# One hybrid layer step: two recurrent mixers, RMS norms, gated feed-forward

A Trainium2 kernel in Tile, and a series of changes to it. Each change is traced through the code, then its result is given.

The kernel splits 1056 tokens into three blocks b and runs every large matrix product as a list of units, each a chain of TensorE matmuls into a PSUM bank followed by an evacuation. Activations and weights are split into a high and a low float32r part; weight tiles pass through two `raw` slots and five `whi`/`wlo` slots, paced by `t_split`. Norms, gates, the two kinds of mixer and the weight splits are Python generators, and `hook()` advances them between matmuls so that their instructions are interleaved with the units. `finish(key)` forces a generator to its end before the unit that needs its result. Dependencies between engines and the reuse of slots are tracked per tile, in the order in which the code issues the accesses.

## The inputs

The reference program's inputs, by name, type and shape:

~~~text
x_prompt: float32 [1, 1024, 1024]
x_sample: float32 [8, 4, 1024]
state_conv: float32 [1, 8, 3, 1024]
state_mlstm_C: float32 [1, 8, 4, 128, 128]
state_mlstm_n: float32 [1, 8, 4, 128]
state_mlstm_m: float32 [1, 8, 4]
state_hgrn_S: float32 [1, 8, 4, 128, 128]
norm_mix: float32 [1, 1024]
w_in: float32 [1, 1024, 4104]
b_in: float32 [1, 4104]
conv_w: float32 [1, 4, 1024]
conv_b: float32 [1, 1024]
mlstm_norm: float32 [1, 512]
hgrn_lb_logits: float32 [2, 512]
hgrn_norm: float32 [1, 512]
w_out: float32 [1, 1024, 1024]
norm_ffn: float32 [1, 1024]
w_gate: float32 [1, 1024, 2816]
w_up: float32 [1, 1024, 2816]
w_down: float32 [1, 2816, 1024]
norm_final: float32 [1024]
~~~

## The kernel

This version passes the check below. Parts that the changes do not touch are left out, as marked.

~~~python
from contextlib import ExitStack
import numpy as np
import concourse.bass as bass
import concourse.tile as tile
from concourse import mybir
from concourse._compat import with_exitstack
F32 = mybir.dt.float32
F32R = mybir.dt.float32r
U8 = mybir.dt.uint8
AF = mybir.ActivationFunctionType
OP = mybir.AluOpType
D = 1024
T = 1056
KT = D // 128
BL = [288, 384, 384]
OFF = [0, 288, 672]
NPR = [256, 384, 384]
NCH = [2, 3, 3]
C0 = [0, 2, 5]
NB = 3
H = 4
SEQS = 8
DS = 4
NFT = 22
CHUNKS = [(0, 2), (2, 4), (6, 4), (10, 4), (14, 4), (18, 4)]
EPS = 1e-6
QS = 128 ** -0.5
LEVELS = [1, 2, 4, 8]
V_G1, V_G2, V_GF, V_BIN, V_BG, V_CW, V_CB, V_MN, V_HN, V_LB, NV = 0, 8, 16, 24, 56, 57, 89, 97, 101, 105, 113
@with_exitstack
def hybrid_step(ctx: ExitStack, tc: tile.TileContext, i, o):
    nc = tc.nc
    ctx.enter_context(tc.manual_schedule())
    cn = ctx.enter_context(tc.tile_pool(name="cn", bufs=1))
    act = ctx.enter_context(tc.tile_pool(name="act", bufs=1))
    wp = ctx.enter_context(tc.tile_pool(name="wp", bufs=1))
    psum = ctx.enter_context(tc.tile_pool(name="psum", bufs=1, space=bass.MemoryType.PSUM))
    dram = ctx.enter_context(tc.tile_pool(name="dram", bufs=1, space=bass.MemoryType.DRAM))
    def bank(tag="mx"):
        return psum.tile([128, 512], F32, tag=tag, name=tag, bufs={"mm": 3, "mx": 4, "so": 1}[tag])
# ... lines 41 to 43 left out
    def start(gen, key, wait=1):
        active.append([gen, key, wait])
    def hook():
        for e in list(active):
            e[2] -= 1
            if e[2] > 0:
                continue
            try:
                e[2] = next(e[0]) or 1
            except StopIteration:
                active.remove(e)
                done.add(e[1])
    def finish(key):
        while key not in done:
            hook()
    NW, NRAW = 5, 2
    raws, his, los = {}, {}, {}
    def load(t):
        raws[t] = wp.tile([128, 1024], F32, tag="raw", name="raw", bufs=NRAW)
        tiles[t](raws[t])
    def split(t, pool):
        while t not in raws or (t and t - 1 not in his):
            yield 1
        hi = his[t] = wp.tile([128, 1024], F32R, tag="whi", name="whi", bufs=NW)
        lo = los[t] = wp.tile([128, 1024], F32R, tag="wlo", name="wlo", bufs=NW)
        n, raw = tile_n[t], raws[t]
        for c in range(0, n, 512):
            if c:
                yield 2
            s = slice(c, c + 512)
            nc.scalar.activation(hi[:, s], raw[:, s], AF.Copy)
            (nc.gpsimd if pool else nc.vector).tensor_tensor(lo[:, s], raw[:, s], hi[:, s].bitcast(F32), op=OP.subtract)
        if t + NRAW < len(tiles):
            load(t + NRAW)
    tile_n = {}
    def wtile(src, n=1024):
        def f(raw):
            nc.sync.dma_start(raw[:, :n], src)
        tiles.append(f)
        tile_n[len(tiles) - 1] = n
        return len(tiles) - 1
    def wdtile(f0, nf, mp):
        src = i["wd"].rearrange("(f p) d -> p f d", p=128)[:, f0:f0 + nf, mp * 256:(mp + 1) * 256]
        def f(raw):
            nc.sync.dma_start(raw[:, :nf * 256].rearrange("p (f c) -> p f c", c=256), src)
        tiles.append(f)
        tile_n[len(tiles) - 1] = nf * 256
        return len(tiles) - 1
    def unit(t, rhs, nk, b, evac, stride=128, coff=0, post=None, tag="mm"):
        units.append(dict(t=t, rhs=rhs, nk=nk, b=b, evac=evac, stride=stride, coff=coff, post=post, tag=tag))
    def emit_unit(u):
        t, n = u["t"], BL[u["b"]]
        ps = bank(u["tag"])
        rh, rl = u["rhs"]()
        hi, lo = his[t], los[t]
        nk = u["nk"]
        for k in range(nk):
# ... lines 101 to 104 left out
            nc.tensor.matmul(ps[:, :n], wl, rh[:, k, :], start=False, stop=(k == nk - 1))
            if k % 2 and k < nk - 1:
                hook()
        u["evac"](ps)
        if u["post"]:
            u["post"]()
        hook()
    vec = cn.tile([128, NV], F32, name="vec")
    cst = cn.tile([128, 360], F32, name="cst")
    msk = cn.tile([128, 64], U8, name="msk")
    mxt = [None] * NB
    for b_ in range(NB):
        mxt[b_] = act.tile([128, KT, BL[b_]], F32, name=f"mx{b_}")
    def load_x(b):
        for m in range(0, KT, 2):
            nc.sync.dma_start(mxt[b][:, m:m + 2], i["xT"][:, m:m + 2, OFF[b]:OFF[b] + BL[b]])
    load_x(0)
    nc.scalar.dma_start(vec, i["vec"])
    ident, maskneg, seqm, mneg4 = cst[:, 0:128], cst[:, 128:256], cst[:, 256:264], cst[:, 264:296]
    mk = {1: msk[:, 0:16], 2: msk[:, 16:32], 4: msk[:, 32:48], 8: msk[:, 48:64]}
    nc.scalar.preload_act_table_set("sqrt_and_others")
    onesq = cn.tile([128, 128], F32, name="onesq")
    nc.vector.memset(onesq, 1.0)
    ones = onesq[:, 0:1]
    epsc = cn.tile([128, 1], F32, name="epsc")
    nc.vector.memset(epsc, EPS)
    mhalf = cn.tile([128, 3], F32, name="mhalf")
    nc.vector.memset(mhalf, -0.5)
    def col(j):
        return vec[:, j:j + 1]
    hh, hl = [None] * NB, [None] * NB
    def ntile(tag="nt"):
        if tag in ("raw", "W"):
            return mp.tile([128, 387], F32, tag=tag, name=tag, bufs=2 if tag == "raw" else 1)
        if tag == "fa":
            return fpool[0].tile([128, 384], F32, tag=tag, name=tag, bufs=2)
        return cn.tile([128, 384], F32, tag=tag, name=tag, bufs=1 if tag == "na" else 2)
    def norm_acc(x, b, m, accs, new, add=nc.vector):
        if m == 0:
            accs[b] = dst = new()
        else:
            dst = ntile()
        n = BL[b]
        nc.scalar.activation(dst[:, :n], x[:, m, :], AF.Square)
        if m:
            add.tensor_tensor(accs[b][:, :n], accs[b][:, :n], dst[:, :n], op=OP.add)
    def norm_rstd(b, acc, w=(2, 3)):
        n = BL[b]
        yield w[0]
        pc = bank()
        parts = [(t, min(128, n - 128 * t)) for t in range(3)]
        for t, c in parts:
            nc.tensor.matmul(pc[:c, t:t + 1], acc[:, 128 * t:128 * t + c], ones, start=True, stop=True)
        rs = cn.tile([128, 4], F32, tag="nrs", name="nrs", bufs=2)
        for c, t0, t1 in [(128, 0, 3)] if n == 384 else [(128, 0, 2), (32, 2, 3)]:
            nc.vector.tensor_scalar(rs[:c, t0:t1], pc[:c, t0:t1], 1.0 / D, EPS, op0=OP.mult, op1=OP.add)
            nc.gpsimd.tensor_tensor(rs[:c, t0:t1], rs[:c, t0:t1], mhalf[:c, t0:t1], op=OP.pow)
        yield w[1]
        pb = bank()
        for t, c in parts:
            nc.tensor.transpose(pb[:, 128 * t:128 * t + c], rs[:c, t:t + 1].to_broadcast([c, 128]), ident[:c, :c])
        return pb
    def norm_gen(x, b, acc, vg, w=(2, 3), pb=None, lo_dve=(0, 4)):
        if pb is None:
            pb = yield from norm_rstd(b, acc, w)
        n = BL[b]
        hh[b] = act.tile([128, KT, n], F32R, tag=f"hh{b}", name=f"hh{b}")
        hl[b] = act.tile([128, KT, n], F32R, tag=f"hl{b}", name=f"hl{b}")
        for m in range(KT):
            t = ntile()
            nc.vector.scalar_tensor_tensor(t[:, :n], x[:, m, :], col(vg + m), pb[:, :n], op0=OP.mult, op1=OP.mult)
            nc.scalar.activation(hh[b][:, m, :], t[:, :n], AF.Copy)
            (nc.vector if m in lo_dve else nc.gpsimd).tensor_tensor(hl[b][:, m, :], t[:, :n],
                                                                    hh[b][:, m, :].bitcast(F32), op=OP.subtract)
            if m % 2:
                yield 1
    p1 = ExitStack()
    mp = p1.enter_context(tc.tile_pool(name="mixp", bufs=1))
    def tl(tag, n=384, bufs=2, dt=F32, p=128):
        return mp.tile([p, n], dt, tag=tag, name=tag, bufs=bufs)
    b3 = cn.tile([128, 8], F32, name="b3")
    nbf = cn.tile([128, 4], F32, name="nbf")
    lbt = cn.tile([128, 8], F32, name="lbt")
    omlb = cn.tile([128, 4], F32, name="omlb")
    lb = cn.tile([128, 4], F32, name="lb")
    def vec_consts():
        nc.vector.tensor_tensor(b3, vec[:, V_BIN:V_BIN + 8], vec[:, V_CW + 24:V_CW + 32], op=OP.mult)
        nc.vector.tensor_tensor(b3, b3, vec[:, V_CB:V_CB + 8], op=OP.add)
        nc.vector.tensor_scalar_mul(nbf, vec[:, V_BIN + 20:V_BIN + 24], -1.0)
        l0, l1 = vec[:, V_LB:V_LB + 4], vec[:, V_LB + 4:V_LB + 8]
        nc.vector.tensor_tensor(lb, l0, l1, op=OP.max)
        nc.vector.tensor_tensor(lbt[:, 0:4], l0, lb, op=OP.subtract)
        nc.vector.tensor_tensor(lbt[:, 4:8], l1, lb, op=OP.subtract)
        nc.scalar.activation(lbt, lbt, AF.Exp)
        nc.vector.tensor_tensor(lbt[:, 4:8], lbt[:, 0:4], lbt[:, 4:8], op=OP.add)
        nc.vector.reciprocal(lbt[:, 4:8], lbt[:, 4:8])
        nc.vector.tensor_tensor(lb, lbt[:, 0:4], lbt[:, 4:8], op=OP.mult)
        nc.vector.tensor_scalar(omlb, lb, -1.0, 1.0, op0=OP.mult, op1=OP.add)
    mcar = cn.tile([4, 1], F32, name="mcar")
    cols = cn.tile([128, 8, 3, 4], F32, name="cols")
    scol = cn.tile([128, 3], F32, name="scol")
    m0s = cn.tile([4, 8], F32, name="m0s")
    d_bc = dram.tile([4, 2, 1056], F32, name="d_bc")
    d_sc = dram.tile([3, 4, 32], F32, name="d_sc")
    nc.vector.memset(mcar, 0.0)
    def gates_evac(b):
        def ev(ps):
            start(gates(ps, b), ("g", b), 1)
            active[-1][2] = next(active[-1][0])
        return ev
    def gates(ps, b):
        n, npr, ncb = BL[b], NPR[b], NCH[b]
        o0, c0 = OFF[b], C0[b]
        lo, hi = slice(0, 4), slice(32, 36)
        A, B, Cc = (mp.tile([36, 384], F32, tag=x, name=x) for x in ("gA", "gB", "gC"))
        me = mp.tile([4, 385], F32, tag="gm", name="gm")
        ig, f, lf, a = A[lo, :n], A[hi, :n], B[lo, :n], B[hi, :n]
        nc.scalar.activation(ig, ps[lo, :n], AF.Identity, bias=vec[lo, V_BG:V_BG + 1])
        nc.scalar.activation(f, ps[hi, :n], AF.Identity, bias=vec[hi, V_BG:V_BG + 1])
        yield 1
        nc.scalar.activation(a, f, AF.Abs)
        nc.scalar.activation(a, a, AF.Exp, scale=-1.0)
        nc.scalar.activation(a, a, AF.Ln, bias=1.0)
        nc.vector.scalar_tensor_tensor(lf, f, 0.0, a, op0=OP.min, op1=OP.subtract)
        nc.vector.tensor_copy(me[:, 0:1], mcar)
        m = me[:, 1:1 + npr]
        Fr = Cc[lo, :npr]
        for c in range(0, npr, 128):
            nc.vector.tensor_tensor_scan(Fr[:, c:c + 128], ones[0:4, 0:1].to_broadcast([4, 128]), lf[:, c:c + 128], 0.0,
                                         op0=OP.mult, op1=OP.add)
        nc.vector.tensor_tensor_scan(m, lf[:, :npr], ig[:, :npr], mcar, op0=OP.add, op1=OP.max)
        if b == 0:
            gates_sample(ig, lf)
        nc.vector.tensor_copy(mcar, m[:, npr - 1:npr])
        g, ng, em, wi, wl = A[lo, :npr], Cc[lo, :npr], B[hi, :npr], B[lo, :npr], A[hi, :npr]
        def c3(x):
            return x.rearrange("p (c t) -> p c t", t=128)
        nc.vector.tensor_tensor(g, ig[:, :npr], Fr, op=OP.subtract)
        nc.vector.tensor_tensor(ng, Fr, m, op=OP.subtract)
        nc.scalar.activation(em, m, AF.Exp, scale=-2.0)
        m0 = c3(me[:, 0:npr])[:, :, 0:1].to_broadcast([4, ncb, 128])
        nc.vector.tensor_tensor(c3(wi), c3(ng), m0, op=OP.add)
        nc.scalar.activation(wi, wi, AF.Exp)
        nc.vector.tensor_tensor(c3(wl), c3(g), c3(ng)[:, :, 127:128].to_broadcast([4, ncb, 128]), op=OP.add)
        nc.scalar.activation(wl, wl, AF.Exp)
        nc.sync.dma_start(d_bc[:, 0, o0:o0 + npr], ng)
        nc.sync.dma_start(d_bc[:, 1, o0:o0 + npr], wi)
        load_bc(0, b)
        yield 8 if b == 0 else 5
        p0, p1_ = bank(), bank()
        for c in range(ncb):
            s = slice(c * 128, c * 128 + 128)
            nc.tensor.transpose(p0[:, c * 4:c * 4 + 4], A[lo, s], ident[lo, lo])
            nc.tensor.transpose(p1_[:, c * 8:c * 8 + 4], B[hi, s], ident[hi, hi])
            nc.tensor.transpose(p1_[:, c * 8 + 4:c * 8 + 8], A[hi, s], ident[hi, hi])
        nc.vector.tensor_copy(cols[:, c0:c0 + ncb, 0, :], p0[:, :ncb * 4].rearrange("p (c h) -> p c h", h=4))
        nc.vector.tensor_copy(cols[:, c0:c0 + ncb, 1:3, :].rearrange("p c j h -> p c (j h)"),
                              p1_[:, :ncb * 8].rearrange("p (c h) -> p c h", h=8))
        if b == 2:
            nc.sync.dma_start(o["mp"], mcar)
    def gates_sample(ig, lf):
        def t5(name):
            return mp.tile([4, 40], F32, tag=name, name=name)
        def v5(x):
            return x.rearrange("p (s t) -> p s t", t=5)
        def s4(x):
            return x[:, 256:288].rearrange("p (s t) -> p s t", t=4)
# ... lines 272 to 276 left out
        nc.vector.tensor_copy(v5(ige)[:, :, 1:5], s4(ig))
        nc.vector.tensor_copy(v5(ige)[:, :, 0:1], m0s[:, :, None])
        nc.vector.tensor_tensor_scan(Fe, rm, lfe, 0.0, op0=OP.mult, op1=OP.add)
        nc.vector.tensor_tensor_scan(me, lfe, ige, 0.0, op0=OP.add, op1=OP.max)
        r = mp.tile([4, 5, 8, 4], F32, tag="srow", name="srow")
        F4, m4 = v5(Fe)[:, :, 1:5], v5(me)[:, :, 1:5]
        g, em, wl, ng, wi = (r[:, j] for j in range(5))
        nc.vector.tensor_tensor(g, s4(ig), F4, op=OP.subtract)
        nc.vector.tensor_tensor(ng, F4, m4, op=OP.subtract)
        nc.scalar.activation(em, m4, AF.Exp, scale=-2.0)
        nc.vector.tensor_tensor(wi, ng, m0s[:, :, None].to_broadcast([4, 8, 4]), op=OP.add)
        nc.scalar.activation(wi, wi, AF.Exp)
        nc.vector.tensor_tensor(wl, g, ng[:, :, 3:4].to_broadcast([4, 8, 4]), op=OP.add)
        nc.scalar.activation(wl, wl, AF.Exp)
        mo = mp.tile([4, 8], F32, tag="mso", name="mso")
        nc.vector.tensor_copy(mo[:, :, None], m4[:, :, 3:4])
        nc.sync.dma_start(o["ms"], mo)
        nc.sync.dma_start(d_sc.rearrange("j h t -> h j t"), r[:, 0:3].rearrange("p j s t -> p j (s t)"))
        nc.sync.dma_start(d_bc[:, 0, 256:288], ng.rearrange("p s t -> p (s t)"))
        nc.sync.dma_start(d_bc[:, 1, 256:288], wi.rearrange("p s t -> p (s t)"))
        for j in range(3):
            nc.sync.dma_start(scol[:, j:j + 1], d_sc[j].rearrange("h t -> (h t)")[:, None])
    def bc_row(row, n):
        return bass.AP(tensor=row.tensor, offset=row.offset, ap=[[0, 128], [1, n]])
    S = {}
    cvo = cn.tile([128, 8, 27], F32, name="cvo")
    hist = cn.tile([128, 8, 3], F32, name="hist")
    hS = cn.tile([128, 8, 24], F32, name="hS")
    nc.vector.memset(hist, 0.0)
    ss_ = {n_: cn.tile([128, 4, 32], F32, name=n_) for n_ in ("sq", "sk", "sv", "so")}
    def conv_evac(kind, h, b):
        j = h if kind == "q" else 4 + h
        def ev(ps):
            n, npr = BL[b], NPR[b]
            raw = mp.tile([128, 387], F32, tag="raw", name="raw", bufs=2)
            acc = tl("c" + kind, 384, 1 if kind == "q" else 2)
            S[kind, h, b] = acc
            nc.vector.tensor_copy(raw[:, 0:3], hist[:, j, :])
            nc.scalar.activation(raw[:, 3:3 + npr], ps[:, :npr], AF.Identity, bias=col(V_BIN + j))
            nc.scalar.activation(acc[:, :n], ps[:, :n], AF.Identity, bias=b3[:, j:j + 1], scale=col(V_CW + 24 + j))
            if b < 2:
                nc.vector.tensor_copy(hist[:, j, :], raw[:, npr:npr + 3])
            else:
                nc.vector.tensor_copy(cvo[:, j, 0:3], raw[:, npr:npr + 3])
            if b == 0:
                rs = mp.tile([128, 8, 7], F32, tag="rs", name="rs", bufs=1)
                nc.vector.tensor_copy(rs[:, :, 0:3], hS[:, j, :].rearrange("p (s t) -> p s t", t=3))
                nc.scalar.activation(rs[:, :, 3:7], ps[:, 256:288].rearrange("p (s t) -> p s t", t=4),
                                     AF.Identity, bias=col(V_BIN + j))
                nc.vector.tensor_copy(cvo[:, j, 3:27].rearrange("p (s t) -> p s t", t=3), rs[:, :, 4:7])
            for tp in range(3):
                w = col(V_CW + 8 * tp + j)
                nc.vector.scalar_tensor_tensor(acc[:, :npr], raw[:, tp:tp + npr], w, acc[:, :npr],
                                               op0=OP.mult, op1=OP.add)
                if b == 0:
                    a4 = acc[:, 256:288].rearrange("p (s t) -> p s t", t=4)
                    nc.vector.scalar_tensor_tensor(a4, rs[:, :, tp:tp + 4], w, a4, op0=OP.mult, op1=OP.add)
            nc.scalar.activation(raw[:, :n], acc[:, :n], AF.Sigmoid)
            nc.vector.tensor_tensor(acc[:, :n], acc[:, :n], raw[:, :n], op=OP.mult)
            if b == 0:
                nc.gpsimd.tensor_copy(ss_["s" + kind][:, h, :], acc[:, 256:288])
        return ev
    def act_evac(name, tag, func, bj, h, b, bufs=1, silu=False):
        def ev(ps):
            n = BL[b]
            t = tl(tag, 384, bufs)
            S[name, h, b] = t
            nc.scalar.activation(t[:, :n], ps[:, :n], func, bias=col(bj))
            if silu:
                nc.vector.scalar_tensor_tensor(t[:, :n], ps[:, :n], col(bj), t[:, :n], op0=OP.add, op1=OP.mult)
            if b == 0 and name in ("v", "o"):
                nc.gpsimd.tensor_copy(ss_["s" + name][:, h, :], t[:, 256:288])
        return ev
    Cst = {}
    cpo = o["Cp"]
    npo = cn.tile([128, 4], F32, name="npo")
    def load_bc(h, b):
        ng, wi = tl("ngb", 384, 1), tl("wib", 388, 2)
        S["ng", h, b], S["wi", h, b] = ng, wi
        n = NPR[b]
        nc.sync.dma_start(ng[:, :n], bc_row(d_bc[h, 0, OFF[b]:OFF[b] + n], n))
        nc.sync.dma_start(wi[:, :n], bc_row(d_bc[h, 1, OFF[b]:OFF[b] + n], n))
    def norm_cols(s, sqs, nch, d2=None, p=128):
        if d2 is None:
            nc.vector.tensor_scalar(s[:p, :nch], sqs[:p, :nch], 1.0 / 128, EPS, op0=OP.mult, op1=OP.add)
        else:
            nc.vector.tensor_scalar_mul(d2[:p, :nch], d2[:p, :nch], EPS)
            nc.vector.scalar_tensor_tensor(s[:p, :nch], sqs[:p, :nch], 1.0 / 128, d2[:p, :nch],
                                           op0=OP.mult, op1=OP.add)
        nc.gpsimd.tensor_tensor(s[:p, :nch], s[:p, :nch], mhalf[:p, :nch], op=OP.pow)
    def mix_a(h, b):
# ... lines 368 to 371 left out
        W = mp.tile([128, 387], F32, tag="W", name="W", bufs=1)
# ... lines 373 to 392 left out
        vt = mp.tile([128, 3, 130], F32, tag="vt", name="vt", bufs=1)
# ... lines 394 to 401 left out
        C = mp.tile([128, 3, 130], F32, tag="C", name="C", bufs=2)
# ... lines 403 to 428 left out
        sm = mp.tile([128, 3, 4], F32, tag="sm", name="sm", bufs=2)
# ... lines 430 to 449 left out
    PB = cn.tile([128, 128], F32, name="PB")
    ktm = cn.tile([128, 4, 128], F32, name="ktm")
    for z in (PB, ktm):
        nc.gpsimd.memset(z, 0.0)
    def sample_core(h_off, w, vnorm, st_in, decay, out_state, n_io, d2, k_scale):
        qS, kS, vS, oS = (ss_[x] for x in ("sq", "sk", "sv", "so"))
        sts = {}
        def fetch(s):
            st = mp.tile([128, 4, 130], F32, tag="st", name="st", bufs=2)
            sts[s] = st
            nc.sync.dma_start(st[:, :, 0:128], st_in[s].rearrange("h k v -> k h v"))
# ... lines 461 to 478 left out
        def prep(s):
            st = sts[s]
            vm = vms[s] = mp.tile([128, 130], F32, tag="svm", name="svm", bufs=2)
            qz = qzs[s] = mp.tile([128, 4, 32], F32, tag="qz", name="qz", bufs=2)
            nc.gpsimd.memset(qz, 0.0)
            nc.gpsimd.tensor_copy(qz[:, :, 4 * s:4 * s + 4], qS[:, :, 4 * s:4 * s + 4])
            nc.vector.tensor_scalar_mul(vm[:, 0:w], vt[:, 0:w], seqm[:, s:s + 1])
            if w == 129:
                nc.gpsimd.tensor_copy(st[:, :, 128:129], n_io[0][:, 4 * s:4 * s + 4, None])
# ... lines 488 to 513 left out
        sm = mp.tile([128, 3, 4], F32, tag="sm", name="sm", bufs=2)
# ... lines 515 to 529 left out
    def sample_a():
# ... lines 531 to 545 left out
        W = tl("sW", 32, 1)
# ... lines 547 to 556 left out
    ATs = [cn.tile([128, 3, 128], F32, name=f"AT{j}") for j in range(2)]
# ... lines 558 to 560 left out
    gS = cn.tile([128, 4, 8], F32, name="gS")
    Sst = {}
    def f_evac(h, b):
        def ev(ps):
            n = BL[b]
            f, k = tl("ngb", 384, 1), tl("ck", 384, 2)
            S["f", h, b], S["kb", h, b] = f, k
            nc.scalar.activation(f[:, :n], ps[:, :n], AF.Sigmoid, bias=col(V_BIN + 20 + h))
            nc.scalar.activation(k[:, :n], ps[:, :n], AF.Sigmoid, bias=nbf[:, h:h + 1], scale=-1.0)
            nc.vector.tensor_scalar(f[:, :n], f[:, :n], omlb[:, h:h + 1], lb[:, h:h + 1], op0=OP.mult, op1=OP.add)
            nc.vector.tensor_scalar_mul(k[:, :n], k[:, :n], omlb[:, h:h + 1])
        return ev
    def mix_b(h, b):
        ncb, npr, n = NCH[b], NPR[b], BL[b]
        q, f, k = S["qb", h, b], S["f", h, b], S["kb", h, b]
        AT = ATs[atn[0] % 2]
# ... lines 577 to 580 left out
        def prod(ps, a, c_, lo=0):
            for c in range(ncb):
                s = slice(c * 128, c * 128 + 128)
                nc.tensor.matmul(ps[:, s], a[:, s], c_[:, s], start=True, stop=True)
            if lo:
                nc.tensor.matmul(ps[32 * h:32 * h + 32, 256:288], a[:, 256:288], c_[:, 256:288], start=True, stop=True,
                                 tile_position=(0, 32 * h))
        def quads(fn):
            for j in range(4):
                fn(slice(32 * j, 32 * j + 32))
# ... lines 591 to 594 left out
        def dg(js):
            nc.vector.tensor_tensor(AT[js, :ncb, js], ps[js, :npr].rearrange("p (c t) -> p c t", t=128)[:, :, js],
                                    ident[js, None, js].to_broadcast([32, ncb, 32]), op=OP.mult)
# ... lines 598 to 619 left out
            def v2(x, m=nn, l=lv):
                return x[:, :m].rearrange("p (n two l) -> p n two l", two=2, l=l)
# ... lines 622 to 631 left out
                def ext(js):
                    src = pc[js, :, js].rearrange("p c (n two l) -> p c n two l", two=2, l=lv)[:, :, :, 1, :]
                    dst = AT[js, :ncb, js].rearrange("p c (n two l) -> p c n two l", two=2, l=lv)[:, :, :, 1, :]
                    m = mk[lv][js].rearrange("p (n l) -> p n l", l=lv)
                    nc.vector.copy_predicated(dst, m[:, None].to_broadcast([32, ncb, 16 // lv, lv]), src)
# ... lines 637 to 666 left out
        vt = mp.tile([128, 3, 130], F32, tag="vt", name="vt", bufs=1).rearrange("p c k -> p (c k)")
# ... lines 668 to 674 left out
        C = mp.tile([128, 3, 130], F32, tag="C", name="C", bufs=2)
# ... lines 676 to 701 left out
        sm = mp.tile([128, 3, 4], F32, tag="sm", name="sm", bufs=2)
# ... lines 703 to 718 left out
    def sample_b():
        yield from sample_core(4, 128, V_HN, i["S0"], lambda h, s: gS[:, h, s:s + 1], o["Ss"], None, None, None)
    def hrhs(b):
        return lambda: (hh[b], hl[b])
    def spawn(gen, *key):
        return lambda: start(gen(), key)
    def in_group(ts, b, evs, posts):
        for t, ev, po in zip(ts, evs, posts):
            unit(t, hrhs(b), KT, b, ev, post=po)
    ti = 0
    wa = i["wA"]
    tg = wtile(wa[0])
    for h in range(H):
        ts = [wtile(wa[1 + 4 * h + j]) for j in range(4)]
        for b in range(NB):
            if h == 0:
                unit(tg, hrhs(b), KT, b, gates_evac(b))
            evs = [conv_evac("q", h, b), conv_evac("k", h, b),
                   act_evac("v", "v", AF.Identity, V_BIN + 8 + h, h, b),
                   act_evac("o", "go", AF.Sigmoid, V_BIN + 12 + h, h, b, 2)]
            posts = [(lambda h, b: lambda: load_bc(h, b))(h, b) if h else None, None,
                     spawn((lambda h, b: lambda: mix_a(h, b))(h, b), "a", h, b), None]
            if h == H - 1 and b == 0:
                posts[3] = spawn(sample_a, "sa")
            in_group(ts, b, evs, posts)
    for h in range(H):
        ts = [wtile(wa[17 + 4 * h + j]) for j in range(4)]
        for b in range(NB):
            evs = [f_evac(h, b), act_evac("qb", "cq", AF.Sigmoid, V_BIN + 16 + h, h, b, silu=True),
                   act_evac("vb", "v", AF.Identity, V_BIN + 24 + h, h, b),
                   act_evac("g", "go", AF.Sigmoid, V_BIN + 28 + h, h, b, 2, silu=True)]
            posts = [None, spawn((lambda h, b: lambda: mix_b(h, b))(h, b), "b", h, b), None, None]
            in_group(ts, b, evs, posts)
    naccs = {}
    def mix_split(b):
        n = BL[b]
        mt = mxt[b]
        hh[b] = act.tile([128, KT, n], F32R, tag=f"hh{b}", name=f"hh{b}")
        hl[b] = act.tile([128, KT, n], F32R, tag=f"hl{b}", name=f"hl{b}")
        for m in range(KT):
            need = [("a" if m < 4 else "b", m % 4, b)] + ([("sb",)] if b == 0 else [])
            while any(k not in done for k in need):
                yield
            nc.scalar.activation(hh[b][:, m, :], mt[:, m, :], AF.Copy)
            nc.vector.tensor_tensor(hl[b][:, m, :], mt[:, m, :], hh[b][:, m, :].bitcast(F32), op=OP.subtract)
            yield 1
        load_x(b)
    def out_evac(m, b):
        def ev(ps):
            x = mxt[b]
            nc.vector.tensor_tensor(x[:, m, :], x[:, m, :], ps[:, :BL[b]], op=OP.add)
            norm_acc(x, b, m, naccs, lambda: ntile("raw" if b < 2 else "na"))
        return ev
    wo = [wtile(i["wo"][m]) for m in range(KT)]
    first_wo = len(units)
    order = [(m, b) for b in range(NB) for m in range(5)] + [(m, b) for b in range(NB) for m in range(5, KT)]
    for m, b in order:
        post = None
        if m == KT - 1:
            post = spawn((lambda b: lambda: norm_gen(mxt[b], b, naccs[b], V_G2, ((2, 3), (4, 3), (8, 3))[b]))(b), "n2", b)
        unit(wo[m], hrhs(b), KT, b, out_evac(m, b), post=post)
    first_ff = len(units)
    fpool = [None]
    ffh, ffl, sgt = {}, {}, {}
    def gate_evac(f, b):
        def ev(ps):
            sgt[b] = fpool[0].tile([128, 384], F32, tag="sg", name="sg", bufs=2)
            nc.scalar.activation(sgt[b][:, :BL[b]], ps[:, :BL[b]], AF.Silu)
        return ev
    def up_evac(f, b, c0):
        def ev(ps):
            n = BL[b]
            if f == c0:
                ffh[b] = fpool[0].tile([128, 4, n], F32R, tag=f"ffh{b}", name=f"ffh{b}")
                ffl[b] = fpool[0].tile([128, 4, n], F32R, tag=f"ffl{b}", name=f"ffl{b}")
            t = sgt[b]
            nc.vector.tensor_tensor(t[:, :n], t[:, :n], ps[:, :n], op=OP.mult)
            nc.scalar.activation(ffh[b][:, f - c0, :], t[:, :n], AF.Copy)
            nc.vector.tensor_tensor(ffl[b][:, f - c0, :], t[:, :n], ffh[b][:, f - c0, :].bitcast(F32), op=OP.subtract)
        return ev
    def down_evac(m, b, last):
        def ev(ps):
            x = mxt[b]
            nc.vector.tensor_tensor(x[:, m, :], x[:, m, :], ps[:, :BL[b]], op=OP.add)
            if last:
                norm_acc(x, b, m, naccs, lambda: ntile("fa"))
        return ev
    def final_gen(b):
        n = BL[b]
        pb = yield from norm_rstd(b, naccs[b])
        x = mxt[b]
        for m in range(KT):
            nc.vector.scalar_tensor_tensor(x[:, m, :], x[:, m, :], col(V_GF + m), pb[:, :n], op0=OP.mult, op1=OP.mult)
            if m % 2:
                nc.sync.dma_start(o["yT"][:, m - 1:m + 1, OFF[b]:OFF[b] + n], x[:, m - 1:m + 1, :])
    for ci, (c0, nf) in enumerate(CHUNKS):
        last = ci == len(CHUNKS) - 1
        wf = [(f, wtile(i["wgu"][2 * f]), wtile(i["wgu"][2 * f + 1])) for f in range(c0, c0 + nf)]
        fb = [(w, b) for b in range(NB) for w in wf] if ci == 0 else [(w, b) for w in wf for b in range(NB)]
        for (f, tga, tup), b in fb:
            unit(tga, hrhs(b), KT, b, gate_evac(f, b))
            unit(tup, hrhs(b), KT, b, up_evac(f, b, c0), tag="mx")
        wds = [wdtile(c0, nf, mp_) for mp_ in range(4)]
        order = [(m, b) for m in range(KT) for b in range(NB)] if not last else \
            [(m, b) for b in (1, 2, 0) for m in range(KT)]
        for m, b in order:
            post = None
            if last and m == KT - 1:
                post = spawn((lambda b: lambda: final_gen(b))(b), "fin", b)
            unit(wds[m // 2], (lambda b: lambda: (ffh[b], ffl[b]))(b), nf, b, down_evac(m, b, last),
                 stride=256, coff=(m % 2) * 128, post=post)
    n_t = len(tiles)
    first, last_u = {}, {}
    for ui, u in enumerate(units):
        first.setdefault(u["t"], ui)
        last_u[u["t"]] = ui
    t_split, prev = [], 0
    for t in range(n_t):
        e = max(prev, first[t] - 8, last_u[t - NW] + 1 if t >= NW else 0)
        assert e <= first[t], (t, e, first[t])
        t_split.append(e)
        prev = e
    load(0)
    nc.scalar.dma_start(cst, i["cst"])
    for t in range(1, NRAW):
        load(t)
    load_x(1)
    load_x(2)
    nc.sync.dma_start(m0s, i["m0"])
    nc.sync.dma_start(hS, i["hist"])
    SQT = [("qw", 384, 2), ("qw", 384, 2), ("wib", 388, 2), ("wib", 388, 2), ("ck", 384, 2), ("ck", 384, 2),
           ("go", 384, 2), ("go", 384, 2)]
    def startup(b):
        x, n = mxt[b], BL[b]
        acc = ntile("W" if b == 1 else "na")[:, :n]
        first = None
        for m in range(KT):
            sq = tl(*SQT[(0, 1, 6, 7)[m % 4]])[:, :n]
            nc.scalar.activation(sq, x[:, m, :], AF.Square)
            if m:
                nc.vector.tensor_tensor(acc, first if m == 1 else acc, sq, op=OP.add)
            else:
                first = sq
        yield from norm_gen(x, b, acc, V_G1, (4, 3))
    def startup0():
        x, n = mxt[0], BL[0]
        pw = bank()
        for _ in range(6):
            nc.tensor.matmul(pw[:, 0:128], onesq, onesq, start=True, stop=True)
        ps = bank()
        for m in range(KT):
            sq = tl(*SQT[m])[:, :n]
            if m % 3 == 0:
                nc.scalar.activation(sq, x[:, m, :], AF.Square)
            else:
                (nc.vector if m % 3 == 1 else nc.gpsimd).tensor_tensor(sq, x[:, m, :], x[:, m, :], op=OP.mult)
            nc.tensor.matmul(ps[:, :n], onesq, sq, start=(m == 0), stop=(m == KT - 1))
        rs = ntile("na")
        nc.scalar.activation(rs[:, :n], ps[:, :n], AF.Sqrt, bias=epsc, scale=1.0 / D)
        nc.vector.reciprocal(rs[:, :n], rs[:, :n])
        for _ in norm_gen(x, 0, None, V_G1, pb=rs):
            pass
    startup0()
    for _ in split(0, False):
        pass
    nc.vector.tensor_copy(msk, cst[:, 296:360])
    vec_consts()
    nxt = 1
    b0_first = 3 + 12 * H
    for ui, u in enumerate(units):
        while nxt < n_t and t_split[nxt] <= ui:
            start(split(nxt, ui >= first_ff or nxt < 8), ("w", nxt), 1)
            nxt += 1
            if t_split[nxt - 1] >= first[nxt - 1] - 1:
                finish(("w", nxt - 1))
        if u["t"]:
            finish(("w", u["t"]))
        if ui < 2:
            start(startup(ui + 1), ("n1", ui + 1))
        if ui in (5, 10):
            finish(("n1", ui // 5))
        if ui == b0_first:
            finish(("sa",))
        if ui == b0_first + 12 * (H - 1) + 8:
            start(sample_b(), ("sb",))
        for b in range(NB):
            if ui == first_wo - 4 * (NB - 1 - b):
                start(mix_split(b), ("split", b))
            if ui == first_wo + 5 * b:
                finish(("split", b))
        if first_ff <= ui < first_ff + 12 and (ui - first_ff) % 4 == 0:
            finish(("n2", (ui - first_ff) // 4))
        if ui == first_ff:
            p1.close()
            fpool[0] = ctx.enter_context(tc.tile_pool(name="ffp", bufs=1))
        emit_unit(u)
    while active:
        hook()
_OUT = {"yT": (128, KT, T), "cv": (128, 8, 27), "Cp": (4, 128, 128), "np": (128, 4), "mp": (4, 1), "Sp": (4, 128, 128),
        "Cs": (8, 4, 128, 128), "ns": (128, 32), "ms": (4, 8), "Ss": (8, 4, 128, 128)}
def _constants():
    p = np.arange(128)
    cst = np.zeros((128, 360), np.float32)
    cst[:, 0:128] = np.eye(128)
    cst[:, 128:256] = np.where(p[:, None] <= p[None, :], 0.0, -1e30)
    cst[:, 256:264] = (p[:, None] % 32) // 4 == np.arange(8)[None, :]
    s, t = (p % 32)[:, None], np.arange(32)[None, :]
    cst[:, 264:296] = np.where((s // 4 == t // 4) & (s <= t), 0.0, -1e30)
    msk = cst[:, 296:360]
    r = p % 32
    for j, l in enumerate(LEVELS):
        n = np.arange(16) // l
        msk[:, 16 * j:16 * j + 16] = ((r[:, None] // (2 * l)) == n[None, :]) & ((r[:, None] % (2 * l)) < l)
    return cst
def _prepare(x):
    def cols(a):
        return np.asarray(a).reshape(-1, 128).T
    def tiles(w):
        k, n = w.shape
        return w.reshape(k // 128, 128, n // 128, 128).transpose(2, 1, 0, 3).reshape(n // 128, 128, k)
# ... lines 939 to 956 left out
    xall = np.concatenate([xp[:256], x["x_sample"].reshape(32, 1024), xp[256:]], axis=0)
    wgu = np.stack([tiles(x["w_gate"][0]), tiles(x["w_up"][0])], axis=1).reshape(44, 128, 1024)
    cst = _constants()
    return {
        "xT": xall.T.reshape(8, 128, T).transpose(1, 0, 2), "vec": vec, "cst": cst,
        "wA": wA, "wo": tiles(x["w_out"][0]), "wgu": wgu, "wd": x["w_down"][0],
        "hist": x["state_conv"][0].reshape(8, 3, 8, 128).transpose(3, 2, 0, 1).reshape(128, 8, 24),
# ... lines 964 to 966 left out
def _finish(r):
    y = r["yT"].transpose(2, 1, 0).reshape(T, 1024)
    cv = r["cv"]
    conv_p = cv[:, :, 0:3].transpose(2, 1, 0).reshape(1, 1, 3, 1024)
    conv_s = cv[:, :, 3:27].reshape(128, 8, 8, 3).transpose(2, 3, 1, 0).reshape(1, 8, 3, 1024)
    yp = np.concatenate([y[:256], y[288:]], axis=0)
    return (yp.reshape(1, 1024, 1024), y[256:288].reshape(8, 4, 1024),
            conv_p, r["Cp"][None, None], r["np"].T[None, None], r["mp"].T[None], r["Sp"][None, None],
            conv_s, r["Cs"][None], r["ns"].reshape(128, 8, 4).transpose(1, 2, 0)[None], r["ms"].T[None], r["Ss"][None])
def kernel(**inputs):
# ... lines 977 to 980 left out
    ia = {k[3:]: nc.dram_tensor(k, a.shape, mybir.dt.from_np(a.dtype), kind="ExternalInput").ap()
          for k, a in arrays.items()}
    oa = {k: nc.dram_tensor("out_" + k, s, F32, kind="ExternalOutput").ap() for k, s in _OUT.items()}
# ... lines 984 to 989 left out
~~~

## The check

Each version is built for the chip and then run in the instruction-level simulator with its race detector on. The run must end, and the outputs must be finite and agree with the reference within bounds. A version can fail by a data race (a PSUM bank conflict among them), a semaphore race, a deadlock, NaN or inf, wrong values, a read of memory that it has not written, or a refusal by the build. The simulator fills memory that was never written with NaN and refuses most reads of bytes that still belong to an earlier tile. Tile gives a tile its slot at its first write; tiles of one tag take their slots in the order in which the code first writes them, while other ready work may be reordered; a deadlock over slots is found when the kernel is built.

## Change 1, to the kernel above

~~~diff
--- before.py
+++ after.py
@@ -122,7 +122,7 @@
     nc.scalar.dma_start(vec, i["vec"])
     ident, maskneg, seqm, mneg4 = cst[:, 0:128], cst[:, 128:256], cst[:, 256:264], cst[:, 264:296]
     mk = {1: msk[:, 0:16], 2: msk[:, 16:32], 4: msk[:, 32:48], 8: msk[:, 48:64]}
-    nc.scalar.preload_act_table_set("sqrt_and_others")
+    nc.scalar.preload_act_table_set("natural_log_exp_and_others")
     onesq = cn.tile([128, 128], F32, name="onesq")
     nc.vector.memset(onesq, 1.0)
     ones = onesq[:, 0:1]
@@ -775,7 +775,7 @@
     for m, b in order:
         post = None
         if m == KT - 1:
-            post = spawn((lambda b: lambda: norm_gen(mxt[b], b, naccs[b], V_G2, ((2, 3), (4, 3), (8, 3))[b]))(b), "n2", b)
+            post = spawn((lambda b: lambda: norm_gen(mxt[b], b, naccs[b], V_G2))(b), "n2", b)
         unit(wo[m], hrhs(b), KT, b, out_evac(m, b), post=post)
     first_ff = len(units)
     fpool = [None]
@@ -839,49 +839,39 @@
         t_split.append(e)
         prev = e
     load(0)
-    nc.scalar.dma_start(cst, i["cst"])
+    nc.sync.dma_start(cst, i["cst"])
+    nc.vector.tensor_copy(msk, cst[:, 296:360])
     for t in range(1, NRAW):
         load(t)
     load_x(1)
     load_x(2)
     nc.sync.dma_start(m0s, i["m0"])
     nc.sync.dma_start(hS, i["hist"])
-    SQT = [("qw", 384, 2), ("qw", 384, 2), ("wib", 388, 2), ("wib", 388, 2), ("ck", 384, 2), ("ck", 384, 2),
-           ("go", 384, 2), ("go", 384, 2)]
     def startup(b):
-        x, n = mxt[b], BL[b]
-        acc = ntile("W" if b == 1 else "na")[:, :n]
-        first = None
+        x = mxt[b]
         for m in range(KT):
-            sq = tl(*SQT[(0, 1, 6, 7)[m % 4]])[:, :n]
-            nc.scalar.activation(sq, x[:, m, :], AF.Square)
-            if m:
-                nc.vector.tensor_tensor(acc, first if m == 1 else acc, sq, op=OP.add)
-            else:
-                first = sq
-        yield from norm_gen(x, b, acc, V_G1, (4, 3))
+            norm_acc(x, b, m, naccs, lambda: ntile("W" if b == 1 else "na"), nc.gpsimd)
+            if m % 2:
+                yield 1
+        yield from norm_gen(x, b, naccs[b], V_G1)
     def startup0():
         x, n = mxt[0], BL[0]
-        pw = bank()
-        for _ in range(6):
-            nc.tensor.matmul(pw[:, 0:128], onesq, onesq, start=True, stop=True)
         ps = bank()
         for m in range(KT):
-            sq = tl(*SQT[m])[:, :n]
-            if m % 3 == 0:
-                nc.scalar.activation(sq, x[:, m, :], AF.Square)
+            sq = ntile()
+            if m % 2:
+                nc.vector.tensor_tensor(sq[:, :n], x[:, m, :], x[:, m, :], op=OP.mult)
             else:
-                (nc.vector if m % 3 == 1 else nc.gpsimd).tensor_tensor(sq, x[:, m, :], x[:, m, :], op=OP.mult)
-            nc.tensor.matmul(ps[:, :n], onesq, sq, start=(m == 0), stop=(m == KT - 1))
+                nc.scalar.activation(sq[:, :n], x[:, m, :], AF.Square)
+            nc.tensor.matmul(ps[:, :n], onesq, sq[:, :n], start=(m == 0), stop=(m == KT - 1))
         rs = ntile("na")
-        nc.scalar.activation(rs[:, :n], ps[:, :n], AF.Sqrt, bias=epsc, scale=1.0 / D)
-        nc.vector.reciprocal(rs[:, :n], rs[:, :n])
+        nc.scalar.activation(rs[:, :n], ps[:, :n], AF.Ln, bias=epsc, scale=1.0 / D)
+        nc.scalar.activation(rs[:, :n], rs[:, :n], AF.Exp, scale=-0.5)
         for _ in norm_gen(x, 0, None, V_G1, pb=rs):
             pass
     startup0()
     for _ in split(0, False):
         pass
-    nc.vector.tensor_copy(msk, cst[:, 296:360])
     vec_consts()
     nxt = 1
     b0_first = 3 + 12 * H
~~~

The change selects a different activation table set, computes the first rstd by Ln and Exp, moves the cst load and msk copy, resets the n2 waits, and rebuilds startup on norm_acc with yields. Two things are to be checked: whether norm_rstd's read of the W accumulator precedes mix_a's first write of W, and whether the msk copy follows the DMA that fills cst.

`start(startup(ui + 1), ("n1", ui + 1))` runs before unit 0 is emitted. With `nk` = 8 a unit has four printed hooks: k = 1, 3, 5 and the last line of `emit_unit`. startup(1) squares two rows per hook, so unit 0 covers m = 0 to 7. Unit 1's first hook enters `norm_rstd`, which yields 2, and its third hook issues the matmuls that read `acc`. mix_a(0, 0) is started by the post of unit 3. Every startup access to the single W slot therefore precedes mix_a's first write.

`nc.sync.dma_start(cst, i["cst"])` now stands directly above the copy into `msk`. The copy reads bytes that the DMA writes, so it waits for the DMA's completion.

`rs` becomes exp(-0.5 ln v), which is the same v^-0.5. The Trainium skill (ScalarE: Activation LUTs) states that a table load is placed before each activation that needs one. The `finish` calls for n2 still stand before each block's first gate unit.

Verdict: it passes the check.

Result: the version passed the check.

## Change 2, to the kernel above

~~~diff
--- before.py
+++ after.py
@@ -887,7 +887,7 @@
     b0_first = 3 + 12 * H
     for ui, u in enumerate(units):
         while nxt < n_t and t_split[nxt] <= ui:
-            start(split(nxt, ui >= first_ff or nxt < 8), ("w", nxt), 1)
+            start(split(nxt, ui >= first_ff), ("w", nxt), 1)
             nxt += 1
             if t_split[nxt - 1] >= first[nxt - 1] - 1:
                 finish(("w", nxt - 1))
@@ -906,8 +906,8 @@
                 start(mix_split(b), ("split", b))
             if ui == first_wo + 5 * b:
                 finish(("split", b))
-        if first_ff <= ui < first_ff + 12 and (ui - first_ff) % 4 == 0:
-            finish(("n2", (ui - first_ff) // 4))
+        if ui >= first_ff and ui < first_ff + 6 and (ui - first_ff) % 2 == 0:
+            finish(("n2", (ui - first_ff) // 2))
         if ui == first_ff:
             p1.close()
             fpool[0] = ctx.enter_context(tc.tile_pool(name="ffp", bufs=1))
~~~

The change moves the early weight tiles' lo subtraction from nc.gpsimd to nc.vector and calls finish on the three n2 generators at first_ff, first_ff + 2 and first_ff + 4. Two things are to be checked: whether every norm_gen has written hh[b] and hl[b] before the first gate unit of that b, and whether split on nc.vector keeps the raw, whi and wlo slots free of circular waits.

`CHUNKS[0]` is (0, 2), so `fb` gives each b four units: b = 0 at first_ff to +3, b = 1 at +4 to +7, b = 2 at +8 to +11. The new test is true at offsets 0, 2 and 4. `finish` calls `hook` until the key is in `done`, which happens only after the m loop of `norm_gen` has ended. All three generators were started by the m = 7 units before first_ff, so each call ends. hh[1] and hl[1] are complete two units before their first reader, and hh[2] and hl[2] four units before.

Tile 0 is already split with `split(0, False)`; the first edit moves tiles 1 to 7. Tile 5 reuses tile 0's slots: `last_u[0]` is 10, so its split starts at unit 11, and `first[5]` is 15. The matmuls that free a `wlo` slot are thus issued before the VectorE write that waits for them. `load(t + NRAW)` follows the last read of raw tile t. Each wait points back to work already issued, so no circle forms.

Verdict: it passes the check.

Result: the version passed the check.

## Change 3, to the kernel above

~~~diff
--- before.py
+++ after.py
@@ -775,7 +775,7 @@
     for m, b in order:
         post = None
         if m == KT - 1:
-            post = spawn((lambda b: lambda: norm_gen(mxt[b], b, naccs[b], V_G2, ((2, 3), (4, 3), (8, 3))[b]))(b), "n2", b)
+            post = spawn((lambda b: lambda: norm_gen(mxt[b], b, naccs[b], V_G2))(b), "n2", b)
         unit(wo[m], hrhs(b), KT, b, out_evac(m, b), post=post)
     first_ff = len(units)
     fpool = [None]
@@ -813,11 +813,11 @@
                 nc.sync.dma_start(o["yT"][:, m - 1:m + 1, OFF[b]:OFF[b] + n], x[:, m - 1:m + 1, :])
     for ci, (c0, nf) in enumerate(CHUNKS):
         last = ci == len(CHUNKS) - 1
-        wf = [(f, wtile(i["wgu"][2 * f]), wtile(i["wgu"][2 * f + 1])) for f in range(c0, c0 + nf)]
-        fb = [(w, b) for b in range(NB) for w in wf] if ci == 0 else [(w, b) for w in wf for b in range(NB)]
-        for (f, tga, tup), b in fb:
-            unit(tga, hrhs(b), KT, b, gate_evac(f, b))
-            unit(tup, hrhs(b), KT, b, up_evac(f, b, c0), tag="mx")
+        for f in range(c0, c0 + nf):
+            tga, tup = wtile(i["wgu"][2 * f]), wtile(i["wgu"][2 * f + 1])
+            for b in range(NB):
+                unit(tga, hrhs(b), KT, b, gate_evac(f, b))
+                unit(tup, hrhs(b), KT, b, up_evac(f, b, c0), tag="mx")
         wds = [wdtile(c0, nf, mp_) for mp_ in range(4)]
         order = [(m, b) for m in range(KT) for b in range(NB)] if not last else \
             [(m, b) for b in (1, 2, 0) for m in range(KT)]
~~~

The change gives all n2 generators the default waits and makes the first feed-forward chunk loop over b inside each f, as the other chunks do. Two things are to be checked: whether norm_gen has written all of hh[b] and hl[b] before the reordered units for b = 1 and b = 2 read them, and whether the wtile order and t_split still respect the NW weight slots.

For f = 0 the first chunk now has b = 0 at offsets 0 and 1 from first_ff, b = 1 at 2 and 3, b = 2 at 4 and 5. The `finish` calls for n2 of b = 1 and b = 2 remain at 4 and 8, so the hooks must complete the work sooner. Each unit has four printed hooks. norm_gen(1) starts in the last hook of unit first_ff - 4. Waits of 2 and 3 bring its transposes and m = 0, 1 to the first hook of first_ff - 2, and that unit's other hooks issue m = 2 to 7. norm_gen(2) starts three units later, so its m = 7 is issued in the last hook of first_ff + 1. Both precede their first readers, at 2 and 4.

The `wtile` calls keep their order, gate then up for each f: tiles 41 to 44, then 45 to 48 for `wds`. `last_u[41]` becomes first_ff + 4, and tile 46, which reuses its slot, is first needed at first_ff + 18. Tiles 43 and 44 start splitting at offsets -2 and -1 and are needed at 6 and 7. The assert on `t_split` holds.

Verdict: it passes the check.

Result: the version passed the check.

## Change 4, to the kernel above

~~~diff
--- before.py
+++ after.py
@@ -850,15 +850,17 @@
            ("go", 384, 2), ("go", 384, 2)]
     def startup(b):
         x, n = mxt[b], BL[b]
-        acc = ntile("W" if b == 1 else "na")[:, :n]
-        first = None
+        sqs = []
         for m in range(KT):
-            sq = tl(*SQT[(0, 1, 6, 7)[m % 4]])[:, :n]
+            sq = tl(*SQT[m])[:, :n]
+            sqs.append(sq)
             nc.scalar.activation(sq, x[:, m, :], AF.Square)
-            if m:
-                nc.vector.tensor_tensor(acc, first if m == 1 else acc, sq, op=OP.add)
-            else:
-                first = sq
+            if m % 2:
+                nc.vector.tensor_tensor(sqs[m - 1], sqs[m - 1], sq, op=OP.add)
+        acc = ntile("W" if b == 1 else "na")
+        nc.vector.tensor_tensor(sqs[0], sqs[0], sqs[2], op=OP.add)
+        nc.vector.tensor_tensor(sqs[4], sqs[4], sqs[6], op=OP.add)
+        nc.vector.tensor_tensor(acc[:, :n], sqs[0], sqs[4], op=OP.add)
         yield from norm_gen(x, b, acc, V_G1, (4, 3))
     def startup0():
         x, n = mxt[0], BL[0]
~~~

The change makes startup keep eight squares in the SQT tiles and add them as a tree, instead of accumulating them one by one into acc. Two things are to be checked: whether startup(2) can hold two wib slots at once alongside the wi tile that load_bc(0, 0) fills for mix_a, and whether the in-place adds bring each of the eight squares into acc exactly once.

`SQT` gives m = 2 and m = 3 the tag `wib`, which has two slots. In unit 0's last hook `gates` calls `load_bc(0, b)`, whose DMA into `wi` takes one slot. That slot is held for mix_a(0, 0), which is started only by the post of unit 3. startup(2) starts at unit 1, and in its first step the m = 2 square takes the other slot. The m = 3 square then needs a third.

Neither holder can leave. `sqs[2]` is last read by the add into `sqs[0]`, which comes after the add of `sqs[3]`, the tile still waiting. `wi` waits for mix_a, whose q, k and v are evacuated by ScalarE activations in units 1 to 3, behind the stuck Square. `tc.manual_schedule()` makes ScalarE issue its instructions in the order in which the kernel wrote them. The circle is closed.

The pair adds give `sqs[0]`, `sqs[2]`, `sqs[4]` and `sqs[6]`, and the last three adds join these, so each square counts once. The sum is right, but the build cannot place the m = 3 square.

Verdict: it deadlocks.

Result: the version deadlocked.

~~~text
DeadlockException: Deadlock detected!
Tile wib_386 (needed by I-387, InstActivation from kernel.py::857) is waiting for a slot of tag 'wib' (without tag= or offset=, a tile's tag is its name) of pool 'mixp' (bufs=2); all of that tag's slots are held by wib_358, wib_384.
If the tiles on a line above must be live at the same time, raise bufs= for their tag or give some of them another tag.
  line 986, in kernel: with tile.TileContext(nc) as tc:
~~~
